# A change to a kernel

A Trainium2 kernel in raw Bass. Each change is traced through the code before it is run; then its result is given, and at the end why.

## The inputs

From the reference program:

~~~python
D_MODEL = 1024
BATCH = 1
SEQ = 256
DEPTH = 1
ROPE_THETA = 10000.0
NORM_EPS = 1e-6
Q_BLOCK = 128
MLA_HEADS = 8
MLA_NOPE_DIM = 64
MLA_ROPE_DIM = 32
MLA_QK_DIM = MLA_NOPE_DIM + MLA_ROPE_DIM
MLA_V_DIM = 64
MLA_Q_LORA = 768
MLA_KV_LORA = 256
MLA_WIDTH = MLA_HEADS * MLA_V_DIM
DIFF_HEADS = 4
DIFF_HEAD_DIM = 64
DIFF_V_DIM = 2 * DIFF_HEAD_DIM
DIFF_WIDTH = DIFF_HEADS * DIFF_V_DIM
N_BRANCHES = 2
IN_WIDTH = MLA_Q_LORA + MLA_KV_LORA + MLA_ROPE_DIM + 3 * DIFF_WIDTH + N_BRANCHES * D_MODEL
N_EXPERTS = 32
TOP_K = 4
D_EXPERT = D_MODEL
SWIGLU_ALPHA = 1.702
SWIGLU_LIMIT = 7.0
kernel_name = 'hybrid_mla_diffattn_gated_moe'
~~~

The reference program's inputs, by name, type and shape:

~~~text
x: float32 [1, 256, 1024]
attn_norm: float32 [1, 1024]
w_in: float32 [1, 1024, 4640]
mla_q_lat_norm: float32 [1, 768]
mla_kv_lat_norm: float32 [1, 256]
mla_w_uq: float32 [1, 768, 768]
mla_w_ukv: float32 [1, 256, 1024]
mla_q_norm: float32 [1, 96]
mla_k_norm: float32 [1, 96]
diff_q_norm: float32 [1, 64]
diff_k_norm: float32 [1, 64]
diff_lambda_q1: float32 [1, 64]
diff_lambda_k1: float32 [1, 64]
diff_lambda_q2: float32 [1, 64]
diff_lambda_k2: float32 [1, 64]
diff_subln: float32 [1, 128]
w_branch_mla: float32 [1, 512, 1024]
w_branch_diff: float32 [1, 512, 1024]
w_out: float32 [1, 1024, 1024]
ffn_norm: float32 [1, 1024]
w_router: float32 [1, 1024, 32]
b_router: float32 [1, 32]
w_mlp1: float32 [1, 32, 1024, 2048]
b_mlp1: float32 [1, 32, 2048]
w_mlp2: float32 [1, 32, 1024, 1024]
b_mlp2: float32 [1, 32, 1024]
~~~

## The kernel

This version passes the check below. Parts that the changes do not touch are left out, as marked.

~~~python
import math
from contextlib import ExitStack
import numpy as np
import concourse.bass as bass
from concourse import mybir
F32 = mybir.dt.float32
F32R = mybir.dt.float32r
I32 = mybir.dt.int32
ALU = mybir.AluOpType
ACT = mybir.ActivationFunctionType
AX = mybir.AxisListType
P = 128
SEQ, D = 256, 1024
NM = SEQ // P
KD = D // P
EPS = 1e-6
HA, NOPE, ROPE_A, VA = 8, 64, 32, 64
QK_A = NOPE + ROPE_A
Q_LORA, KV_LORA = 768, 256
KQ, KKV = Q_LORA // P, KV_LORA // P
HD, DD = 4, 64
SUB, DV = 2 * HD, 2 * DD
WA, WD = HA * VA, HD * DV
LAMBDA_INIT = 0.8 - 0.6 * math.exp(-0.3 * 0)
E, TOP_K, F = 32, 4, D
# ... lines 26 to 28 left out
PAIRS = E // 2
JOBS = ROUNDS * PAIRS
COLS = ROUNDS * E + 2
O_Q, O_KV = 0, Q_LORA
O_DQ = Q_LORA + KV_LORA + ROPE_A
O_DK, O_DV, O_GATE = O_DQ + WD, O_DQ + 2 * WD, O_DQ + 3 * WD
KVW = KV_LORA + ROPE_A
HALF = 512
RING, SLOT = 12, 2048
HEAD_RING = 8
BUFFERS = RING - 1 - HEAD_RING
EXTRA = 4
WIDE = RING + EXTRA
JOB_CHUNKS = 3 * KD
# ... lines 43 to 48 left out
    for c0, n in ((O_Q, Q_LORA // 2), (O_Q + Q_LORA // 2, Q_LORA // 2), (O_KV, KVW), (O_DQ, WD), (O_DK, WD)):
# ... lines 50 to 59 left out
HEAD = head_chunks()
NHEAD = len(HEAD)
# ... lines 62 to 72 left out
def chunk_index(matrix, k, c0):
    return next(n for n, (w, k0, nk, c, _) in enumerate(HEAD) if (w, c) == (matrix, c0) and k0 <= k < k0 + nk)
def build(nc, x, attn_norm, w_in, q_lat_norm, kv_lat_norm, w_uq, w_ukv, q_norm, k_norm, dq_norm, dk_norm,
# ... lines 76 to 78 left out
    with ctx:
# ... lines 80 to 82 left out
        def sem(name):
            if name not in sems:
                sems[name] = ctx.enter_context(nc.semaphore(name))
            return sems[name]
# ... lines 87 to 101 left out
        v3 = lambda t, a: t.rearrange("p (a b) -> p a b", a=a)
        acc = v3(acc_r[:], NM)
# ... lines 104 to 111 left out
        dv, va = v3(v_r[:, 0:NM * WD], NM), v_r[:, NM * WD:].rearrange("p (m h d) -> p m h d", m=NM, h=HA)
# ... lines 113 to 117 left out
        o_b = qkd_r[:, 0:NM * WD].rearrange("p (m h d) -> p m h d", m=NM, h=HD)
        g_ffn = qkd_r[:, NM * WD:NM * WD + D]
        o_bT, o_aT = v3(qka_r[:, 0:HD * SEQ], HD), v3(qka_r[:, HD * SEQ:2 * HD * SEQ], HD)
        merged, t_sb, tT = xn, xn, v3(feat_r[:], KD)
        soft = v3(soft_r[:], 6)
        scored, probs, probsT = soft[:, 0:2], soft[:, 2:4], soft[:, 4:6]
        b1_sb, b2_sb = qkT_r[0:E, 0:2 * F], qkT_r[0:E, 2 * F:2 * F + D]
# ... lines 125 to 128 left out
        pick = qkT_r[0:E, hot_0 + 3 * NM * P:hot_0 + 3 * NM * P + P].rearrange("p (e s) -> p e s", e=2)
# ... lines 130 to 132 left out
        y_sb = soft_r[:, D:2 * D]
# ... lines 134 to 140 left out
        ident, before, ones = sb("ident", P), sb("before", P), sb("ones", P)
# ... lines 142 to 163 left out
        bank = [ctx.enter_context(nc.psum_tensor(f"bank{i}", [P, HALF], F32)) for i in range(8)]
        matrices = {"w_in": w_in, "w_uq": w_uq, "w_ukv": w_ukv, "w_bd": w_bdiff, "w_ba": w_bmla, "w_out": w_out}
        landed = [sem(f"landed{s}") for s in range(WIDE)]
        ring_used = sem("ring_used")
# ... lines 168 to 174 left out
        def split_views(i):
# ... lines 176 to 178 left out
            lo = slot_of(n) * SLOT
# ... lines 180 to 183 left out
        def norm_rotate(eng, name, qk, m, n, width, r, gains, rot, tab0, tmp):
# ... lines 185 to 198 left out
            for dst, x_, by in ((a, x1, cos), (b, x2, sin), (c, x2, cos), (d, x1, sin)):
                tt(dst, x_, by, ALU.mult).then_inc(sem(f"{name}_rotated"), 1)
# ... lines 201 to 205 left out
        def _(sp):
            sp.dma_start(acc[:, 0], x[0:P, :]).then_inc(sem("x_landed0"), 16)
            sp.dma_start(acc[:, 1], x[P:2 * P, :]).then_inc(sem("x_landed1"), 16)
# ... lines 209 to 215 left out
            for n, (name, k0, nk, c0, cols) in enumerate(HEAD):
                if n == 4:
                    sp.dma_start(g_qlat, gain(q_lat_norm, Q_LORA)).then_inc(sem("lat_gain_landed"), 16)
                    sp.dma_start(g_kvlat, gain(kv_lat_norm, KV_LORA)).then_inc(sem("lat_gain_landed"), 16)
                if 6 <= n < 6 + SMALL // 2:
                    for dst, src in small[2 * (n - 6):2 * (n - 6) + 2]:
                        sp.dma_start(dst, src).then_inc(sem("small_landed"), 16)
                if n >= HEAD_RING:
                    sp.wait_ge(ring_used, n - HEAD_RING + 1)
# ... lines 225 to 231 left out
            def load_pair(i, pair, cycle):
                for c in range(JOB_CHUNKS):
                    n = NHEAD + i * JOB_CHUNKS + c
                    if n - NHEAD >= WIDE or not isinstance(cycle, int):
                        sp.wait_ge(ring_used, CYCLE * cycle + n - WIDE + 1)
                    elif n - NHEAD >= EXTRA:
                        sp.wait_ge(ring_used, min(n - EXTRA - HEAD_RING + 1, NHEAD))
                    elif c == 0:
                        sp.wait_ge(sem("ob_diffed"), NM)
                    elif c == 1:
                        sp.wait_ge(sem("valued"), SUB + HA)
                    elif c == 2:
                        sp.wait_ge(sem("o_turned"), 4)
                    else:
                        sp.wait_ge(ring_used, chunk_index("w_ba", 0, HALF) + 1)
                    for a in range(2):
                        if c < 2 * KD:
                            src = w1_v[2 * pair + a, c % KD, :, c // KD]
                            dst = slot(n).rearrange("p (e g n) -> p e g n", e=2, g=2)[:, a]
                        else:
                            src = w2_v[2 * pair + a, c - 2 * KD]
                            dst = slot(n).rearrange("p (e n) -> p e n", e=2)[:, a]
                        sp.dma_start(dst, src).then_inc(landed[slot_of(n)], 16)
            for i in range(2):
                load_pair(i, i, 0)
# ... lines 257 to 262 stand in the diff
                with sp.If(most > r * SLOTS):
# ... lines 264 to 273 stand in the diff
            pool.memset(before[:], 1.0).then_inc(sem("const_set"), 1)
            pool.memset(ones[:], 1.0).then_inc(sem("const_set"), 1)
            pool.memset(mask[:], 0.0).then_inc(sem("const_set"), 1)
# ... lines 277 to 301 left out
        def _(pe):
            def turn(dst, src, rows=P):
                return pe.transpose(dst, src, ident[0:rows, 0:rows])
            def arrive(n):
                pe.wait_ge(landed[slot_of(n)], 32 * lap_of(n))
            def product(banks, left, chunks, cols, kmax):
                for n in chunks:
# ... lines 309 to 311 left out
                    for m in range(NM):
                        for k in range(k0, k0 + nk):
                            mm = pe.matmul(banks[m][:, 0:cols], left[:, k, m * P:(m + 1) * P], w[:, k - k0, :],
                                           start=(k == 0), stop=(k == kmax - 1), skip_group_check=True)
                    mm.then_inc(ring_used, 1)
            def split_part(banks, n, ks, ms=range(NM)):
                _, k0, nk, _, cols = HEAD[n]
                i = SPLIT.index(n)
                pe.wait_ge(sem("lo_ready"), 2 * i + (2 if ks[-1] == k0 + nk - 1 else 1))
                hi, lo = (v3(v, nk) for v in split_views(i))
                for m in ms:
                    for k in ks:
                        for left, right in ((0, hi), (0, lo), (1, hi)):
                            mm = pe.matmul(banks[m][:, 0:cols], featT[left][:, k, m * P:(m + 1) * P], right[:, k - k0, :],
                                           start=(k == 0 and left == 0 and right is hi),
                                           stop=(k == KD - 1 and left == 1), skip_group_check=True)
                if ks[-1] == k0 + nk - 1 and ms[-1] == NM - 1:
                    mm.then_inc(ring_used, 1)
            def split_product(banks, chunks):
                for n in chunks:
                    split_part(banks, n, range(HEAD[n][1], HEAD[n][1] + HEAD[n][2]))
            pe.wait_ge(sem("ident_ready"), 1)
            for m in range(NM):
                pe.wait_ge(sem("xg_ready"), m + 1)
                for k in range(KD):
# ... lines 337 to 343 stand in the diff
                return bank[2 * (u % 4)], bank[2 * (u % 4) + 1]
# ... lines 345 to 351 stand in the diff
            for m in range(NM):
                b = unit(4 + m)
                pe.wait_ge(sem("lat_ready"), 2 * (m + 1))
                for k in range(KQ + KKV):
                    src = qlat[:, m, k * P:(k + 1) * P] if k < KQ else kvlat[:, m, (k - KQ) * P:(k - KQ + 1) * P]
                    mm = turn(b[k // 4][:, (k % 4) * P:(k % 4 + 1) * P], src)
                mm.then_inc(sem("lat_turned"), 1)
            project(6, O_DK)
            bq = unit(7), unit(8)
            pe.wait_ge(sem("unit_copied"), 2 * 6)
            n0 = chunk_index("w_uq", 0, 0)
            HQ = HA * QK_A // 2
            for i in range(KQ // 2):
                arrive(n0 + i)
                w = head_view(n0 + i)
                for h, b in enumerate(bq):
                    for m in range(NM):
                        for k in (2 * i, 2 * i + 1):
                            mm = pe.matmul(b[m][:, 0:HQ], latT[:, k, m * P:(m + 1) * P], w[:, k - 2 * i, h * HQ:(h + 1) * HQ],
                                           start=(k == 0), stop=(k == KQ - 1), skip_group_check=True)
                mm.then_inc(ring_used, 1)
            n0 = chunk_index("w_ukv", 0, 0)
            arrive(n0)
            w = head_view(n0)
            for h in range(2):
                b = unit(9 + h)
                for m in range(NM):
                    for k in range(KKV):
                        mm = pe.matmul(b[m][:], latT[:, KQ + k, m * P:(m + 1) * P], w[:, k, h * HALF:(h + 1) * HALF],
                                       start=(k == 0), stop=(k == KKV - 1), skip_group_check=True)
            mm.then_inc(ring_used, 1)
            for m in range(NM):
                b = unit(11 + m)
                pe.wait_ge(sem("qkd_ready"), 2 * (m + 1))
                for i in range(SUB):
# ... lines 387 to 394 stand in the diff
                b = bank[s % 2]
                for m in range(NM):
                    if s < SUB:
                        lo = DD * (s % 2)
                        q = dqkT[lo:lo + DD, s // 2, m * P:(m + 1) * P]
                        k = dqkT[lo:lo + DD, SUB // 2 + s // 2, 0:(m + 1) * P]
                    else:
                        q = qkaT[0:QK_A, s - SUB, m * P:(m + 1) * P]
                        k = qkaT[0:QK_A, HA + s - SUB, 0:(m + 1) * P]
# ... lines 404 to 409 stand in the diff
                for i in range(3):
                    mm = turn(bank[2 + s % 2][:, i * P:(i + 1) * P], probs[:, s % 2, i * P:(i + 1) * P])
                mm.then_inc(sem("probs_turned"), 1)
            def values(s):
# ... lines 414 to 421 stand in the diff
                    return dv[:, m, (s // 2) * DV:(s // 2 + 1) * DV] if s < SUB else va[:, m, s - SUB, :]
                pT = probsT[:, s % 2]
                pe.matmul(b[:, 0:n], pT[:, 0:P], v_of(0), start=True, stop=True, skip_group_check=True)
                pe.matmul(b[:, n:2 * n], pT[:, P:2 * P], v_of(0), start=True, stop=False, skip_group_check=True)
                pe.matmul(b[:, n:2 * n], pT[:, 2 * P:3 * P], v_of(1), start=False, stop=True, skip_group_check=True)\
                  .then_inc(sem("valued"), 1)
            def gate_part(s, m):
                g, q = s // 4, s % 4
                n = chunk_index("w_in", 0, O_GATE + g * HALF) + q // 2
# ... lines 431 to 439 stand in the diff
                if s < last:
# ... lines 441 to 446 stand in the diff
            pe.wait_ge(sem("headed"), SUB)
            for i in range(HA):
                if i >= 6:
                    pe.wait_ge(sem("qkaT_copied"), i - 5)
                for a in range(2):
                    for m in range(NM):
# ... lines 453 to 468 stand in the diff
            pe.wait_ge(sem("gates_copied"), 8)
            pe.wait_ge(sem("oT_copied"), 2)
            product((bank[6], bank[7]), o_bT, (chunk_index("w_bd", 0, 0),), HALF, 4)
            pe.wait_ge(sem("headed"), HEADS)
            for m in range(NM):
                for i in range(HD):
                    mm = turn(bank[2 + m][:, i * P:(i + 1) * P],
                              o_a[:, m, 2 * i:2 * i + 2, :].rearrange("p a b -> p (a b)"))
                mm.then_inc(sem("o_turned"), 1)
            product((bank[4], bank[5]), o_bT, (chunk_index("w_bd", 0, HALF),), HALF, 4)
            pe.wait_ge(sem("oT_copied"), 4)
            for h in range(2):
                product((bank[2 * h], bank[2 * h + 1]), o_aT, (chunk_index("w_ba", 0, h * HALF),), HALF, 4)
            def turn_half(src, h, done, ready):
                for m in range(NM):
                    pe.wait_ge(ready, 2 * h + m + 1)
                    for i in range(4):
                        k = 4 * h + i
                        mm = turn(bank[4 + 2 * h + m][:, i * P:(i + 1) * P], src[:, m, k * P:(k + 1) * P])
# ... lines 488 to 490 left out
            for h in range(2):
                n = chunk_index("w_out", 0, h * HALF)
                for i in range(2):
                    if h == 0:
                        pe.wait_ge(sem("featT_ready"), 4 + 2 * (i + 1))
# ... lines 496 to 500 left out
            for i in range(2):
                pe.wait_ge(sem("tT_copied"), 2 * (i + 1))
                for q in range(4):
                    k = 4 * i + q
                    mm = pe.matmul(bank[0][q * E:(q + 1) * E, 0:SEQ], wr[:, k, :], tT[:, k, :],
                                   start=(i == 0), stop=(i == 1), skip_group_check=True)
# ... lines 507 to 509 left out
            for m in range(NM):
                mm = pe.matmul(bank[1][:, m * E:(m + 1) * E], partial[:, m * P:(m + 1) * P], fold[:],
                               start=True, stop=True, skip_group_check=True)
            mm.then_inc(sem("logits"), 1)
            pe.wait_ge(sem("chosen"), NM)
            pe.matmul(bank[2][:, 0:E], before[:], chosen_v[:, 0], start=True, stop=True, skip_group_check=True)
            pe.matmul(bank[2][:, E:2 * E], ones[:], chosen_v[:, 0], start=True, stop=False, skip_group_check=True)
            pe.matmul(bank[2][:, E:2 * E], before[:], chosen_v[:, 1], start=False, stop=True, skip_group_check=True)\
              .then_inc(sem("places"), 1)
            def weights_turn():
                for m in range(NM):
                    mm = pe.matmul(bank[3][:, 0:E], ones[:], chosen_v[:, m], start=(m == 0), stop=(m == 1),
                                   skip_group_check=True)
                mm.then_inc(sem("counts"), 1)
                for m in range(NM):
                    mm = turn(bank[2][0:E, SEQ + m * P:SEQ + (m + 1) * P], weight_v[:, m, 0:E])
                mm.then_inc(sem("weights_turned"), 1)
            def gather():
                for k in range(KD):
                    for m in range(NM):
# ... lines 530 to 536 stand in the diff
                return slot(n)
            def turn_act(half):
# ... lines 539 to 561 stand in the diff
                        mm.then_inc(ring_used, 1)
                        if f == 1 and k == 5:
                            pe.wait_ge(sem("act_ready0"), j + 1)
                            turn_act(0)
                for k in range(KD):
                    if k % 4 == 0:
                        pe.wait_ge(sem(f"aT_copied{k // 4}"), j + 1)
                    w = pair_arrive(i, cycle, 2 * KD + k).rearrange("p (e h n) -> p e h n", e=2, h=2)
                    for h in range(2):
                        for e in range(2):
                            mm = pe.matmul(bank[4 + h][e * SLOTS:(e + 1) * SLOTS, :],
                                           aT[k // 4][:, k % 4, e * SLOTS:(e + 1) * SLOTS], w[:, e, h, :],
                                           start=(k == 0), stop=(k == KD - 1), skip_group_check=True)
                    mm.then_inc(ring_used, 1)
                    if k == 2:
                        pe.wait_ge(sem("act_ready1"), j + 1)
                        turn_act(1)
                        pe.wait_ge(sem("gated_ready"), j + 1)
                        for m in range(NM):
                            mm = turn(bank[2][:, m * P:(m + 1) * P], gated[:, m].rearrange("p e s -> p (e s)"))
# ... lines 582 to 587 stand in the diff
                    pe.wait_ge(sem("weightT_copied"), 1)
                    pe.wait_ge(sem("counted"), 1)
                for m in range(NM):
                    for h in range(2):
                        if first:
                            pe.matmul(bank[2 * m + h][:], weightT[:, m * P:(m + 1) * P], b2_sb[:, h * HALF:(h + 1) * HALF],
# ... lines 594 to 601 stand in the diff
            pair(0, 0, first=True)
            pair(1, 0)
            with pe.Fori(1, PAIRS // 2) as j:
# ... lines 605 to 607 left out
            with pe.Fori(1, ROUNDS) as r:
                with pe.If(most > r * SLOTS):
                    with pe.Fori(0, PAIRS // 2) as j:
                        pair(0, r * (PAIRS // 2) + j)
                        pair(1, r * (PAIRS // 2) + j)
        @block.scalar
        def _(act):
            act.dma_start(g_attn, gain(attn_norm, D)).then_inc(sem("gain_landed"), 16)
            act.wait_ge(sem("const_set"), 8)
            for m in range(NM):
                act.wait_ge(sem(f"x_landed{m}"), 16)
                act.activation(qkd_r[:, m * D:(m + 1) * D], acc[:, m], ACT.Square, accum_out=ssq[:, m:m + 1])\
# ... lines 620 to 622 left out
            def split_hi(i):
                n = SPLIT[i]
                act.wait_ge(landed[slot_of(n)], 32 * lap_of(n))
                if i >= BUFFERS:
                    act.wait_ge(ring_used, SPLIT[i - BUFFERS] + 1)
                _, _, nk, _, cols = HEAD[n]
                act.copy(split_views(i)[0], slot(n, nk * cols)).then_inc(sem("hi_ready"), 1)
            for i in range(4):
# ... lines 631 to 637 stand in the diff
                act.activation(dst, bank[2 * (u % 4) + m][:, 0:n], ACT.Copy, scale=rstd[:, m:m + 1])\
                   .then_inc(sem("unit_copied"), 1)
            act.wait_ge(sem("xgT_turned"), 4)
            for u, c0 in enumerate((O_Q, O_Q + Q_LORA // 2, O_KV)):
                split_hi(2 * u + 3)
                act.wait_ge(ring_used, chunk_index("w_in", 4, c0) + 1)
                for m in range(NM):
                    if u < 2:
                        project_copy(u, m, qlat[:, m, u * Q_LORA // 2:(u + 1) * Q_LORA // 2], Q_LORA // 2)
                    else:
                        project_copy(u, m, kvlat[:, m, :], KVW)
                split_hi(2 * u + 4)
            act.wait_ge(sem("unit_copied"), 6)
# ... lines 651 to 658 left out
            split_hi(9)
            act.wait_ge(ring_used, chunk_index("w_in", 4, O_DQ) + 1)
            for m in range(NM):
                project_copy(3, m, qkd[:, m, 0:SUB, :].rearrange("p a b -> p (a b)"), WD)
            for m in range(NM):
                act.wait_ge(sem("lat_turned"), m + 1)
                for i in range(2):
                    act.copy(latT[:, 4 * i:4 * i + 4, m * P:(m + 1) * P], v3(bank[2 * ((4 + m) % 4) + i][:], 4))\
                       .then_inc(sem("unit_copied"), 1)
            split_hi(10)
            split_hi(11)
            act.wait_ge(ring_used, chunk_index("w_in", 4, O_DK) + 1)
            for m in range(NM):
                project_copy(6, m, qkd[:, m, SUB:, :].rearrange("p a b -> p (a b)"), WD)
            act.wait_ge(sem("unit_copied"), 14)
# ... lines 674 to 681 left out
            act.wait_ge(ring_used, chunk_index("w_uq", 4, 0) + 1)
            for i in range(2):
                for m in range(NM):
                    act.copy(qka[:, m, 4 * i:4 * i + 4, :].rearrange("p a b -> p (a b)"),
                             bank[2 * ((7 + i) % 4) + m][:, 0:4 * QK_A]).then_inc(sem("unit_copied"), 1)
            act.wait_ge(ring_used, chunk_index("w_ukv", 0, 0) + 1)
            for i in range(2):
                for m in range(NM):
                    b = bank[2 * ((9 + i) % 4) + m][:].rearrange("p (h d) -> p h d", h=4)
                    act.copy(qka[:, m, HA + 4 * i:HA + 4 * i + 4, 0:NOPE], b[:, :, 0:NOPE]).then_inc(sem("k_copied"), 1)
                    act.copy(va[:, m, 4 * i:4 * i + 4, :], b[:, :, NOPE:]).then_inc(sem("unit_copied"), 1)
            for m in range(NM):
                act.copy(qka[:, m, HA:, NOPE:], kvlat[:, m, KV_LORA:].unsqueeze(1).broadcast_to([P, HA, ROPE_A]))\
                   .then_inc(sem("k_copied"), 1)
            for m in range(NM):
                act.wait_ge(sem("qkd_turned"), m + 1)
                for i in range(2):
                    act.copy(dqkT[:, 4 * i:4 * i + 4, m * P:(m + 1) * P], v3(bank[2 * ((11 + m) % 4) + i][:], 4))\
                       .then_inc(sem("unit_copied"), 1)
            act.wait_ge(sem("k_copied"), 6)
            act.wait_ge(sem("unit_copied"), 22)
# ... lines 703 to 707 left out
            for m in range(NM):
                act.activation(rstd[:, 16 * m + 8:16 * m + 24], ssq[:, 16 * m + 8:16 * m + 24], ACT.Sqrt, bias=eps[:],
                               scale=1.0 / QK_A).then_inc(sem("qka_rooted"), 1)
# ... lines 711 to 719 stand in the diff
                    act.wait_ge(sem("probs_turned"), s - 1)
                for m in range(NM):
                    c = slice(0, P) if m == 0 else slice(P, 3 * P)
                    act.activation(probs[:, s % 2, c], scored[:, s % 2, c], ACT.Exp, bias=nmax[:, 2 * s + m:2 * s + m + 1],
                                   accum_out=sums[:, 2 * s + m:2 * s + m + 1]).then_inc(sem("exped"), 1)
            def probsT_copy(s):
# ... lines 726 to 728 left out
                act.copy(probsT[:, s % 2], bank[2 + s % 2][:, 0:3 * P]).then_inc(sem("probsT_copied"), 1)
            def gates_copy(s):
                if s % 4 == 3:
                    g = s // 4
                    act.wait_ge(ring_used, chunk_index("w_in", 4, O_GATE + g * HALF) + 1)
                    for m in range(NM):
                        act.activation(gates[:, m, g * HALF:(g + 1) * HALF], bank[6 + m][:], ACT.Copy,
                                       scale=rstd[:, m:m + 1]).then_inc(sem("gates_copied"), 1)
            act.wait_ge(sem("lat_ready"), 4)
            for lo, hi in ((0, SUB), (SUB, SUB + HA)):
                if lo:
                    for i in range(HA):
                        act.wait_ge(sem("qka_turned"), i + 1)
                        act.copy(qkaT[0:QK_A, 2 * i:2 * i + 2, :], v3(bank[i % 6][0:QK_A, :], 2)).then_inc(sem("qkaT_copied"), 1)
# ... lines 743 to 750 stand in the diff
                            split_hi(14 + s // 2)
                    if s == SUB + 1:
                        for m in range(NM):
                            act.wait_ge(sem("ob_diffed"), m + 1)
                            act.activation(tok_r[:, m * WD:(m + 1) * WD], o_b[:, m].rearrange("p a b -> p (a b)"),
                                           ACT.Square).then_inc(sem("ob_squared"), 1)
                    if s == SUB + 3:
                        act.wait_ge(sem("ob_summed"), NM)
                        act.activation(ssq[:, 40:40 + 2 * HD], ssq[:, 40:40 + 2 * HD], ACT.Sqrt, bias=eps[:],
                                       scale=1.0 / DV).then_inc(sem("ob_rooted"), 1)
            act.wait_ge(sem("scores"), SUB + HA)
            act.dma_start(b1_sb, b1).then_inc(sem("bias_landed"), 16)
# ... lines 763 to 774 stand in the diff
            oT_copy(2)
            oT_copy(3)
            split_hi(22)
            for i in range(4):
                h, m = i // 2, i % 2
                act.wait_ge(sem("merged_turned"), i + 1)
                act.copy(featT[0][:, 4 * h:4 * h + 4, m * P:(m + 1) * P], v3(bank[4 + i][:], 4))\
                   .then_inc(sem("featT_hi"), 1)
            split_hi(23)
            for h in range(2):
                for m in range(NM):
                    act.wait_ge(sem("h_ready"), 2 * h + m + 1)
                    act.activation(gate_r[:, (2 * h + m) * HALF:(2 * h + m + 1) * HALF], acc[:, m, h * HALF:(h + 1) * HALF],
                                   ACT.Square, accum_out=ssq[:, 50 + 2 * h + m:51 + 2 * h + m]).then_inc(sem("h_squared"), 1)
            for i in range(4):
                h, m = i // 2, i % 2
                act.wait_ge(sem("t_turned"), i + 1)
                act.copy(tT[:, 4 * h:4 * h + 4, m * P:(m + 1) * P], v3(bank[4 + i][:], 4)).then_inc(sem("tT_copied"), 1)
            act.wait_ge(sem("h_summed"), 1)
# ... lines 794 to 804 stand in the diff
            def pair(j, first=False):
                for f in range(2):
                    act.wait_ge(sem(f"glu_ready{f}"), j + 1)
                    act.activation(sig[:, f], glu[:, f], ACT.Sigmoid, scale=ALPHA).then_inc(sem(f"sig_ready{f}"), 1)
                    act.wait_ge(sem(f"act_turned{f}"), j + 1)
                    act.wait_ge(ring_used, JOB_CHUNKS * j + NHEAD)
                    act.copy(aT[f], v3(bank[6 + f][:], 4)).then_inc(sem(f"aT_copied{f}"), 1)
                act.wait_ge(sem("gated_turned"), j + 1)
                if not first:
                    act.wait_ge(sem("scattered"), 4 * j)
                else:
                    act.wait_ge(sem("weights_turned"), 1)
# ... lines 817 to 827 stand in the diff
            act.wait_ge(sem("counted"), 1)
            most = act.value_load(fullest_i[0:1, 0:1], min_val=0, max_val=SEQ)
            with act.Fori(1, ROUNDS) as r:
                with act.If(most > r * SLOTS):
                    with act.Fori(0, PAIRS) as p_:
                        pair(r * PAIRS + p_)
        @block.vector
        def _(dve):
# ... lines 836 to 843 left out
            for m in range(NM):
                dve.wait_ge(sem(f"x_landed{m}"), 16)
                tt(xn[:, m], acc[:, m], g_attn, ALU.mult).then_inc(sem("xg_ready"), 1)
            def split_lo(i, halves=(0, 1)):
                n = SPLIT[i]
                _, _, nk, _, cols = HEAD[n]
                hi, lo = split_views(i)
                dve.wait_ge(sem("hi_ready"), i + 1)
                for a in halves:
                    c = slice(a * nk * cols // 2, (a + 1) * nk * cols // 2)
                    tt(lo[:, c], slot(n, nk * cols)[:, c], hi[:, c], ALU.subtract).then_inc(sem("lo_ready"), 1)
            def turned_lo(i, k, m, b, before):
                dve.wait_ge(sem("featT_hi"), before + i + 1)
                c = slice(m * P, (m + 1) * P)
                tt(featT[1][:, k:k + 4, c], v3(bank[b][:], 4), featT[0][:, k:k + 4, c], ALU.subtract)\
# ... lines 859 to 865 stand in the diff
                split_lo(i)
            dve.wait_ge(sem("small_landed"), 16 * SMALL)
            link(tt(scratch_m[:, 0:2 * DD], lam_in[:, 0:2 * DD], lam_in[:, 2 * DD:], ALU.mult))
            dve.tensor_reduce(lam[:, 0:2], v3(scratch_m[:, 0:2 * DD], 2), AX.X, ALU.add).then_inc(sem("lambda_summed"), 1)
# ... lines 870 to 876 left out
            for i in range(9, 12):
                split_lo(i)
            for m in range(NM):
                dve.wait_ge(sem("qkd_squared"), m + 1)
                dve.tensor_reduce(ssq[:, 8 + 16 * m:24 + 16 * m], v3(tok_r[:, m * D:(m + 1) * D], 2 * SUB), AX.X, ALU.add)\
# ... lines 882 to 888 left out
            split_lo(12)
# ... lines 890 to 893 left out
            def scale_mask(s):
                dve.wait_ge(sem("scores"), s + 1)
                if s >= 2:
                    dve.wait_ge(sem("exped"), 2 * (s - 1))
                scale = DD ** -0.5 if s < SUB else QK_A ** -0.5
                stt(scored[:, s % 2], bank[s % 2][:, 0:3 * P], scale, mask[:], ALU.mult, ALU.add).then_inc(sem("scored"), 1)
                dve.wait_ge(sem("scored"), s + 1)
# ... lines 901 to 904 left out
            def head_out(s):
                dve.wait_ge(sem("exped"), 2 * (s + 1))
# ... lines 907 to 909 left out
                dst = o_raw[:, :, s, :] if s < SUB else o_a[:, :, s - SUB, :]
# ... lines 911 to 930 left out
            def diff_piece(s):
# ... lines 932 to 942 left out
                elif s in (SUB + 4, SUB + 5):
# ... lines 944 to 947 left out
                    r = rstd[:, 40 + HD * m:40 + HD * (m + 1)].unsqueeze(2).broadcast_to([P, HD, DV])
                    link(tt(o_b[:, m], o_b[:, m], r, ALU.mult))
                    tt(o_b[:, m], o_b[:, m], g_sub[:].unsqueeze(1).broadcast_to([P, HD, DV]), ALU.mult)\
                        .then_inc(sem("ob_ready"), 1)
            for s in range(SUB, SUB + HA + 1):
                if s < SUB + HA:
                    scale_mask(s)
                if s >= SUB + 1:
                    split_lo(14 + (s - 1) // 2, ((s - 1) % 2,))
                    head_out(s - 1)
                diff_piece(s)
            def gate(name, h, g0, b0):
                dve.wait_ge(ring_used, chunk_index(name, 0, h * HALF) + 1)
                for m in range(NM):
                    g = gates[:, m, g0 + h * HALF:g0 + (h + 1) * HALF]
# ... lines 963 to 966 left out
            for h in range(2):
                gate("w_ba", h, 0, 2 * h)
                dve.wait_ge(sem("branch_gated"), 6 + 2 * h)
                for m in range(NM):
# ... lines 971 to 979 stand in the diff
            for h in range(2):
                dve.wait_ge(ring_used, chunk_index("w_out", 4, h * HALF) + 1)
                c = slice(h * HALF, (h + 1) * HALF)
                for m in range(NM):
                    tt(acc[:, m, c], bank[2 * h + m][:], acc[:, m, c], ALU.add).then_inc(sem("h_ready"), 1)
                for m in range(NM):
                    dve.wait_ge(sem("h_ready"), 2 * h + m + 1)
                    tt(t_sb[:, m, c], acc[:, m, c], g_ffn[:, c], ALU.mult).then_inc(sem("hg_ready"), 1)
# ... lines 988 to 994 left out
            dve.wait_ge(sem("scores"), SUB + HA)
            dve.tensor_copy(pick, eye32[:, 0:2].unsqueeze(2).broadcast_to([E, 2, SLOTS])).then_inc(sem("pick_ready"), 1)
# ... lines 997 to 1022 left out
            ins.then_inc(sem("onehot_ready"), 1)
# ... lines 1024 to 1033 left out
            def picks(j):
                return dve.tensor_copy(pick, spread(eye32[:, bass.ds(2 * j, 2)], E))
            def pair(j, first=False):
                dve.wait_ge(sem("onehot_ready"), j + 1)
                if first:
                    dve.wait_ge(sem("weights_ready"), NM)
                else:
                    dve.wait_ge(sem("gated_turned"), j)
# ... lines 1042 to 1048 stand in the diff
                    dve.wait_ge(ring_used, JOB_CHUNKS * j + NHEAD + KD * (f + 1))
                    if not first:
                        dve.wait_ge(sem(f"act_turned{f}"), j)
# ... lines 1052 to 1058 left out
                    tt(act_out[:, f], lin[:, f], sig[:, f], ALU.mult).then_inc(sem(f"act_ready{f}"), 1)
                picks(j + 1).then_inc(sem("pick_ready"), 1)
                if first:
# ... lines 1062 to 1067 stand in the diff
                    a = acc[:, m, h * HALF:(h + 1) * HALF]
                    tt(a, bank[i][:], a, ALU.add).then_inc(sem("acc_added"), 1)
            pair(0, first=True)
# ... lines 1071 to 1078 left out
            with dve.Fori(1, PAIRS) as j:
                pair(j)
            dve.wait_ge(sem("acc_added"), 4 * PAIRS)
# ... lines 1082 to 1092 stand in the diff
    cols = []
    for dim in (ROPE_A, DD):
        inv = (1.0 / (np.float32(10000.0) ** (np.arange(0, dim, 2, dtype=np.float32) / np.float32(dim)))).astype(np.float32)
# ... lines 1096 to 1099 left out
_INS = ['x', 'attn_norm', 'w_in', 'mla_q_lat_norm', 'mla_kv_lat_norm', 'mla_w_uq', 'mla_w_ukv', 'mla_q_norm',
# ... lines 1101 to 1116 left out
~~~

## The check

Each version is built for the chip and then run in the instruction-level simulator with its race detector on. The run must end, and the outputs must be finite and agree with the reference within bounds. A version can fail by a data race, a semaphore race, a deadlock, NaN or inf, wrong values, a read of memory that it has not written, or a refusal by the build. The simulator fills memory that was never written with NaN and refuses most reads of bytes that still belong to an earlier tile.

## Change 1, to the kernel above

~~~diff
--- before.py
+++ after.py
@@ -257,6 +257,11 @@
             with sp.Fori(1, PAIRS // 2) as j:
                 for i in range(2):
                     load_pair(i, 2 * j + i, j)
+            for i in range(2 * NM):
+                m, c = i // 2, slice((i % 2) * HALF, (i % 2 + 1) * HALF)
+                sp.wait_ge(sem("acc_added"), 4 * (PAIRS - 1) + i + 1)
+                sp.dma_start(out[m * P:(m + 1) * P, c], acc[:, m, c]).then_inc(sem("stored"), 16)
+            sp.wait_ge(sem("stored"), 16 * 2 * NM)
             sp.wait_ge(sem("counted"), 1)
             most = sp.value_load(fullest_i[0:1, 0:1], min_val=0, max_val=SEQ)
             with sp.Fori(1, ROUNDS) as r:
@@ -264,10 +269,11 @@
                     with sp.Fori(0, PAIRS // 2) as j:
                         for i in range(2):
                             load_pair(i, 2 * j + i, r * (PAIRS // 2) + j)
-            sp.wait_ge(sem("finished"), 1)
-            for m in range(NM):
-                sp.dma_start(out[m * P:(m + 1) * P, :], acc[:, m]).then_inc(sem("stored"), 16)
-            sp.wait_ge(sem("stored"), 16 * NM)
+                    sp.wait_ge(sem("rounds_added"), r)
+                    for m in range(NM):
+                        sp.dma_start(out[m * P:(m + 1) * P, :], acc[:, m]).then_inc(sem("stored"), 16)
+                    sp.wait_ge(sem("stored"), 16 * 2 * NM + 16 * NM * r)
+                    sp.sem_inc(sem("rounds_stored"), 1)
         @block.gpsimd
         def _(pool):
             pool.memset(ident[:], 0.0).then_inc(sem("const_set"), 1)
@@ -337,7 +343,6 @@
                     mm = turn(bank[2 * m + k // 4][:, (k % 4) * P:(k % 4 + 1) * P], xn[:, m, k * P:(k + 1) * P])
                     if k % 4 == 3:
                         mm.then_inc(sem("xgT_turned"), 1)
-            pe.wait_ge(sem("featT_ready"), 4)
             def unit(u):
                 if u >= 4:
                     pe.wait_ge(sem("unit_copied"), 2 * (u - 3))
@@ -345,7 +350,10 @@
             def project(u, c0):
                 i = chunk_index("w_in", 0, c0)
                 split_product(unit(u), (i, i + 1))
-            project(0, O_Q)
+            for m in range(NM):
+                pe.wait_ge(sem("featT_ready"), 2 * (m + 1))
+                split_part(unit(0), 0, range(KD // 2), (m,))
+            split_part(unit(0), 1, range(KD // 2, KD))
             project(1, O_Q + Q_LORA // 2)
             project(2, O_KV)
             project(3, O_DQ)
@@ -387,8 +395,6 @@
                     mm = turn(b[i // 4][:, (i % 4) * P:(i % 4 + 1) * P],
                               qkd[:, m, 2 * i:2 * i + 2, :].rearrange("p a b -> p (a b)"))
                 mm.then_inc(sem("qkd_turned"), 1)
-            project(13, O_DV)
-            pe.wait_ge(sem("unit_copied"), 2 * 13)
             def scores(s):
                 if s >= 2:
                     pe.wait_ge(sem("scored"), s - 1)
@@ -404,6 +410,8 @@
                     mm = pe.matmul(b[:, m * P:(2 * m + 1) * P], q, k, start=(m == 0), stop=True, skip_group_check=True)
                 mm.then_inc(sem("scores"), 1)
             def probs_turn(s):
+                if s == 0:
+                    pe.wait_ge(sem("unit_copied"), 2 * 14)
                 pe.wait_ge(sem("exped"), 2 * (s + 1))
                 if s >= 2:
                     pe.wait_ge(sem("probsT_copied"), s - 1)
@@ -414,8 +422,6 @@
                 pe.wait_ge(sem("probsT_copied"), s + 1)
                 if s >= 2:
                     pe.wait_ge(sem("headed"), s - 1)
-                if s == 0:
-                    pe.wait_ge(sem("unit_copied"), 2 * 14)
                 n = DV if s < SUB else VA
                 b = bank[4 + s % 2]
                 def v_of(m):
@@ -431,9 +437,19 @@
                 if q == 0 and m == 0 and g >= 1:
                     pe.wait_ge(sem("gates_copied"), 2 * g)
                 split_part((bank[6], bank[7]), n, (2 * q, 2 * q + 1), (m,))
+            HEADS = SUB + HA
+            def o_b_turn(m):
+                pe.wait_ge(sem("ob_ready"), m + 1)
+                pe.wait_ge(sem("scored"), HEADS - 1 + m)
+                for i in range(HD):
+                    mm = turn(bank[m][:, i * P:(i + 1) * P], o_b[:, m, i, :])
+                mm.then_inc(sem("o_turned"), 1)
             def step(s, first, last):
                 if s < last:
-                    scores(s)
+                    if s > 0:
+                        scores(s)
+                    if s == HEADS - 1:
+                        o_b_turn(0)
                     gate_part(s, 0)
                 if s > first:
                     probs_turn(s - 1)
@@ -441,6 +457,11 @@
                     gate_part(s, 1)
                 if s > first:
                     values(s - 1)
+            n0 = chunk_index("w_in", 0, O_DV)
+            split_part(unit(13), n0, range(KD // 2))
+            pe.wait_ge(sem("unit_copied"), 2 * 13)
+            scores(0)
+            split_part(unit(13), n0 + 1, range(KD // 2, KD))
             for s in range(SUB + 1):
                 step(s, 0, SUB)
             pe.wait_ge(sem("qka_ready"), 2 * NM)
@@ -453,16 +474,8 @@
                         mm = turn(bank[i % 6][0:QK_A, (2 * a + m) * P:(2 * a + m + 1) * P], qka[:, m, 2 * i + a, :])
                 mm.then_inc(sem("qka_turned"), 1)
             pe.wait_ge(sem("qkaT_copied"), HA)
-            HEADS = SUB + HA
             for s in range(SUB, HEADS):
                 step(s, SUB, HEADS)
-            def o_b_turn(m):
-                pe.wait_ge(sem("ob_ready"), m + 1)
-                pe.wait_ge(sem("scored"), HEADS - 1 + m)
-                for i in range(HD):
-                    mm = turn(bank[m][:, i * P:(i + 1) * P], o_b[:, m, i, :])
-                mm.then_inc(sem("o_turned"), 1)
-            o_b_turn(0)
             probs_turn(HEADS - 1)
             o_b_turn(1)
             values(HEADS - 1)
@@ -530,7 +543,8 @@
                         mm = pe.matmul(bank[6 + k // 4][:, (k % 4) * P:(k % 4 + 1) * P], t_sb[:, m, k * P:(k + 1) * P],
                                        onehot[:, m].rearrange("p e s -> p (e s)"),
                                        start=(m == 0), stop=(m == 1), skip_group_check=True)
-                mm.then_inc(sem("gathered"), 1)
+                    if k % 4 == 3:
+                        mm.then_inc(sem("gathered"), 1)
             def pair_arrive(i, cycle, c):
                 n = NHEAD + i * JOB_CHUNKS + c
                 pe.wait_ge(landed[slot_of(n)], 32 * (CYCLE // WIDE) * cycle + 32 * lap_of(n))
@@ -539,23 +553,24 @@
                 for c in range(4):
                     mm = turn(bank[6 + half][:, c * P:(c + 1) * P], act_out[:, half, c * P:(c + 1) * P])
                 mm.then_inc(sem(f"act_turned{half}"), 1)
+            def start_u(f, j):
+                pe.wait_ge(sem("pick_ready"), j + 1)
+                for g in range(2):
+                    c0 = g * F + f * HALF
+                    pe.matmul(bank[2 * f + g][:], pick.rearrange("p e s -> p (e s)"), b1_sb[:, c0:c0 + HALF],
+                              start=True, stop=False, skip_group_check=True)
             def pair(i, cycle, first=False):
                 j = 2 * cycle + i
-                pe.wait_ge(sem("xT_copied"), 2 * j + 2)
-                pe.wait_ge(sem("pick_ready"), j + 1)
                 for f in range(2):
-                    ug, ul = bank[2 * f], bank[2 * f + 1]
-                    if not first:
-                        pe.wait_ge(sem("acc_added"), 4 * j - 2 + 2 * f)
-                    else:
-                        pe.wait_ge(sem("bias_landed"), 32)
-                    for g, b in enumerate((ug, ul)):
-                        c0 = g * F + f * HALF
-                        pe.matmul(b[:], pick.rearrange("p e s -> p (e s)"), b1_sb[:, c0:c0 + HALF],
-                                  start=True, stop=False, skip_group_check=True)
+                    if not (first and f == 0):
+                        if not first:
+                            pe.wait_ge(sem("acc_added"), 4 * j - 2 + 2 * f)
+                        start_u(f, j)
                     for k in range(KD):
+                        if f == 0 and k % 4 == 0:
+                            pe.wait_ge(sem("xT_copied"), 2 * j + k // 4 + 1)
                         w = pair_arrive(i, cycle, f * KD + k).rearrange("p (e g n) -> p e g n", e=2, g=2)
-                        for g, b in enumerate((ug, ul)):
+                        for g, b in enumerate((bank[2 * f], bank[2 * f + 1])):
                             for e in range(2):
                                 mm = pe.matmul(b[e * SLOTS:(e + 1) * SLOTS, :], xT[:, k, e * SLOTS:(e + 1) * SLOTS],
                                                w[:, e, g, :], start=False, stop=(k == KD - 1), skip_group_check=True)
@@ -582,6 +597,9 @@
                         mm.then_inc(sem("gated_turned"), 1)
                         if first:
                             weights_turn()
+                    if k == 5:
+                        pe.wait_ge(sem("onehot_ready"), j + 2)
+                        gather()
                 pe.wait_ge(sem("y_copied"), 2 * j + 2)
                 pe.wait_ge(sem("gatedT_copied"), j + 1)
                 if first:
@@ -594,8 +612,8 @@
                                       start=True, stop=False, skip_group_check=True)
                         pe.matmul(bank[2 * m + h][:], gatedT[:, m * P:(m + 1) * P], y_sb[:, h * HALF:(h + 1) * HALF],
                                   start=not first, stop=True, skip_group_check=True).then_inc(sem("scattered"), 1)
-                pe.wait_ge(sem("onehot_ready"), j + 2)
-                gather()
+            pe.wait_ge(sem("bias_landed"), 32)
+            start_u(0, 0)
             pe.wait_ge(sem("onehot_ready"), 1)
             pe.wait_ge(sem("t_scaled"), 2)
             gather()
@@ -631,7 +649,9 @@
                 act.wait_ge(sem("xgT_turned"), i + 1)
                 act.copy(featT[0][:, 4 * (i % 2):4 * (i % 2) + 4, (i // 2) * P:(i // 2 + 1) * P], v3(bank[i][:], 4))\
                    .then_inc(sem("featT_hi"), 1)
-            for i in range(BUFFERS):
+                if i == 1:
+                    split_hi(0)
+            for i in range(1, BUFFERS):
                 split_hi(i)
             act.wait_ge(sem("x_inverted"), 1)
             def project_copy(u, m, dst, n):
@@ -711,9 +731,10 @@
             act.wait_ge(sem("lambda_summed"), 1)
             act.activation(lam[:, 2:4], lam[:, 0:2], ACT.Exp).then_inc(sem("lambda_exped"), 1)
             split_hi(13)
-            act.wait_ge(ring_used, chunk_index("w_in", 4, O_DV) + 1)
-            for m in range(NM):
-                project_copy(13, m, dv[:, m], WD)
+            def oT_copy(i):
+                act.wait_ge(sem("o_turned"), i + 1)
+                dst = o_bT if i < 2 else o_aT
+                act.copy(dst[:, :, (i % 2) * P:(i % 2 + 1) * P], v3(bank[i][:], 4)).then_inc(sem("oT_copied"), 1)
             def exps(s):
                 act.wait_ge(sem("maxed"), 2 * (s + 1))
                 if s >= 2:
@@ -743,8 +764,14 @@
                 for s in range(lo, hi + 1):
                     if s < hi:
                         exps(s)
+                    if s == 0:
+                        act.wait_ge(ring_used, chunk_index("w_in", 4, O_DV) + 1)
+                        for m in range(NM):
+                            project_copy(13, m, dv[:, m], WD)
                     if s - 1 >= lo:
                         probsT_copy(s - 1)
+                    if s >= SUB + HA - 1 and lo:
+                        oT_copy(s - (SUB + HA - 1))
                     if s < hi:
                         gates_copy(s)
                         if s % 2 == 0:
@@ -763,12 +790,6 @@
             act.dma_start(b2_sb, b2).then_inc(sem("bias_landed"), 16)
             act.wait_ge(sem("qkd_turned"), NM)
             act.dma_start(g_ffn, gain(ffn_norm, D)).then_inc(sem("ffn_gain_landed"), 16)
-            def oT_copy(i):
-                act.wait_ge(sem("o_turned"), i + 1)
-                dst = o_bT if i < 2 else o_aT
-                act.copy(dst[:, :, (i % 2) * P:(i % 2 + 1) * P], v3(bank[i][:], 4)).then_inc(sem("oT_copied"), 1)
-            oT_copy(0)
-            oT_copy(1)
             act.wait_ge(sem("gates_copied"), 8)
             for m in range(NM):
                 act.activation(gates[:, m], gates[:, m], ACT.Sigmoid).then_inc(sem("gates_ready"), 1)
@@ -794,11 +815,11 @@
             act.activation(ssq[:, 54:56], ssq[:, 54:56], ACT.Sqrt, bias=eps[:], scale=1.0 / D).then_inc(sem("h_rooted"), 1)
             act.wait_ge(sem("partials"), 1)
             act.copy(partial[:], bank[0][:, 0:SEQ]).then_inc(sem("partial_copied"), 1)
-            def xT_copy():
+            def xT_copy(j):
                 for i in range(2):
+                    act.wait_ge(sem("gathered"), 2 * j + i + 1)
                     act.copy(xT[:, 4 * i:4 * i + 4, :], v3(bank[6 + i][:], 4)).then_inc(sem("xT_copied"), 1)
-            act.wait_ge(sem("gathered"), 1)
-            xT_copy()
+            xT_copy(0)
             for m in range(NM):
                 act.wait_ge(sem("top_negated"), m + 1)
                 act.activation(expd_v[:, m], logit_v[:, m, 0:E], ACT.Exp, bias=negtop[:, m:m + 1]).then_inc(sem("router_exped"), 1)
@@ -817,11 +838,9 @@
                 act.copy(gatedT, bank[2][:, 0:SEQ]).then_inc(sem("gatedT_copied"), 1)
                 if first:
                     act.copy(weightT[:], bank[2][0:E, SEQ:]).then_inc(sem("weightT_copied"), 1)
+                xT_copy(j + 1)
                 act.wait_ge(ring_used, JOB_CHUNKS * j + NHEAD + JOB_CHUNKS)
-                for h in range(2):
-                    act.copy(y_sb[:, h * HALF:(h + 1) * HALF], bank[4 + h][:]).then_inc(sem("y_copied"), 1)
-                act.wait_ge(sem("gathered"), j + 2)
-                xT_copy()
+                act.copy(y_sb[:, 0:HALF], bank[4][:]).then_inc(sem("y_copied"), 1)
             pair(0, first=True)
             with act.Fori(1, PAIRS) as j:
                 pair(j)
@@ -859,7 +878,8 @@
                     .then_inc(sem("featT_ready"), 1)
             for i in range(4):
                 turned_lo(i, 4 * (i % 2), i // 2, i, 0)
-            split_lo(0)
+                if i == 1:
+                    split_lo(0)
             dve.wait_ge(sem("x_rooted"), 1)
             dve.reciprocal(rstd[:, 0:NM], ssq[:, 0:NM]).then_inc(sem("x_inverted"), 1)
             for i in range(1, 9):
@@ -971,9 +991,10 @@
                     c = slice(h * HALF, (h + 1) * HALF)
                     tt(merged[:, m, c], gates[:, m, c], gates[:, m, D + c.start:D + c.stop], ALU.add)\
                         .then_inc(sem("merged_ready"), 1)
-            split_lo(22)
             for i in range(4):
                 turned_lo(i, 4 * (i // 2), i % 2, 4 + i, 4)
+                if i == 1:
+                    split_lo(22)
             split_lo(23)
             dve.wait_ge(sem("ffn_gain_landed"), 16)
             dve.wait_ge(sem("merged_turned"), 4)
@@ -1042,7 +1063,7 @@
                 for m in range(NM):
                     ins = tt(gated[:, m], onehot[:, m], spread(weight_v[:, m, bass.ds(2 * j, 2)]), ALU.mult)
                 ins.then_inc(sem("gated_ready"), 1)
-                dve.wait_ge(sem("gathered"), j + 1)
+                dve.wait_ge(sem("gathered"), 2 * j + 2)
                 dve.wait_ge(sem("gated_ready"), j + 1)
                 onehots(j + 1).then_inc(sem("onehot_ready"), 1)
                 for f in range(2):
@@ -1062,6 +1083,8 @@
                     dve.wait_ge(sem("counts"), 1)
                     link(dve.tensor_reduce(fullest[:, 0:1], bank[3][:, 0:E], AX.X, ALU.max))
                     dve.tensor_copy(fullest_i[:], fullest[:, 0:1]).then_inc(sem("counted"), 1)
+                dve.wait_ge(ring_used, JOB_CHUNKS * j + NHEAD + JOB_CHUNKS)
+                dve.tensor_copy(y_sb[:, HALF:], bank[5][:]).then_inc(sem("y_copied"), 1)
                 for i in range(2 * NM):
                     m, h = i // 2, i % 2
                     dve.wait_ge(sem("scattered"), 4 * j + i + 1)
@@ -1082,11 +1105,12 @@
             most = dve.value_load(fullest_i[0:1, 0:1], min_val=0, max_val=SEQ)
             with dve.Fori(1, ROUNDS) as r:
                 with dve.If(most > r * SLOTS):
+                    dve.wait_ge(sem("stored"), 16 * 2 * NM + 16 * NM * (r - 1))
+                    dve.sem_inc(sem("rounds_begun"), 1)
                     with dve.Fori(0, PAIRS) as p_:
                         pair(r * PAIRS + p_)
                     dve.wait_ge(sem("acc_added"), 4 * PAIRS * (r + 1))
                     dve.sem_inc(sem("rounds_added"), 1)
-            dve.sem_inc(sem("finished"), 1)
 TABLES = 5
 SMALL = 12
 def rope_tables():
~~~

### Trace

1. Hunks in order.
- SP: four stores of `acc` halves after `acc_added`. Each round stores again, with `stored`, `rounds_added`, `rounds_stored`.
- PE: chunk 0 of `project(0)` is split by m; `featT_ready` waits change.
- PE: `project(13)` is cut in two around `scores(0)`; the `2 * 14` wait moves to `probs_turn(0)`.
- PE: `o_b_turn(0)` moves into step 15 (bank 0, `o_turned`).
- PE: `gathered` rises by 2 per gather; gather moves to down-phase k == 5; `start_u` is new.
- ACT: `split_hi(0)` is earlier, unit 13 is copied after `exps(0)`, `oT_copy(0/1)` join the loop, `xT_copy(j)` moves, and only the bank 4 half of y is copied.
- DVE: `split_lo(0)` is earlier and `split_lo(22)` later, `gathered` waits double, bank 5 is copied to `y_sb`, and rounds wait on `stored`.

2. Opening projection. Can PE write bank 0 while it is still read? The input transposes for m=0 sit in banks 0 and 1, for m=1 in banks 2 and 3. `featT_ready >= 2` follows `turned_lo` 0 and 1, each after its ACT copy, so both readers have left banks 0 and 1. The m=0 product writes bank 0. The m=1 product writes bank 1 after 4. `project(1)` uses banks 2 and 3, also after 4. In `split_part`, ks ends at 3, so it waits for `lo_ready` 2. DVE emits that after `turned_lo(1)` and `hi_ready` 1, which ACT posts after its second copy. Neither needs the new PE work. `ms[-1] == NM - 1` holds only for (1,), so `ring_used` rises once for chunk 0. Both halves of k for m=0 are in featT by count 2. Closed.

3. Unit 13, banks 2 and 3. The `unit_copied` total by hand: units 0 to 3 give 8, lat 12, unit 6 14, uq 18, ukv 22, qkd 26, unit 13 28. `scores(0)` comes after 26, so unit 12's banks 0 and 1 are empty and dqkT is complete. Does its `start=True` disturb unit 13's partial sum? The Trainium skill's PSUM page limits the clear to the bank containing the output; bank 0 is not 2 or 3. Closed.

4. Does ACT deadlock there? `split_hi(13)` waits for `ring_used` at SPLIT[10]+1. The split calls put DV at SPLIT 10 and 11: five two-chunk projections precede it, and gates follow at 12. The first DV part ends its own chunk and increments before `scores(0)`. `exps(0)` then needs `scores` 1, already issued by PE. The second DV part needs `lo_ready` 24 from `split_lo(11)`, earlier on DVE. ACT then copies dv, giving 28, and `probs_turn(0)` writes bank 2 only after that. `values(0)` follows on PE, so dv is ready and banks 4 and 5 were emptied at 22. `split_hi(14)` waits for DV's second chunk, also done. `step(0)` skips the second `scores(0)`; `step(8)` still calls `scores(8)`.

5. Step 15. `scores(15)` uses bank 1. `o_b_turn(0)` waits for `scored >= 15`, meaning DVE has read bank 0 for s=14. `ob_ready` comes from `diff_piece` 12 and 13, which need only earlier heads. ACT at s=15 runs `exps(15)`, `probsT_copy(14)`, then `oT_copy(0)`. PE issued the o turn before `probs_turn(14)`, so nothing circles. At s=16, `probs_turn(15)` precedes `o_b_turn(1)`, matching `probsT_copy(15)` then `oT_copy(1)`. o_bT overlies qka_r, whose PE reads ended before `qkaT_copied` 8. `o_turned` keeps its order of four. Closed.

6. Early `start_u(0, 0)` writes banks 0 and 1. Bank 0 held partials; the logits product reads ACT's `partial`, copied from it. Bank 1 held logits, and PE has waited for `chosen` NM before the places product. The chosen masks for both m derive from those logits. The exact DVE reads are in lines left out, and no printed line reads bank 1 afterwards; router exp reads `logit_v`. `bias_landed` 32 and `pick_ready` 1 cover both operands. The gather starts only in banks 6 and 7, so the biases stay accumulable.

7. Gather at k == 5. Counts: initial gather 2, pair 0 4, pair j 2j+4. ACT's `xT_copy(j+1)` asks 2j+3 and 2j+4, and DVE asks 2j+2 before `onehots(j+1)`. All agree for j=0, 1 and 15. Are banks 6 and 7 free at k == 5? PE waited for `aT_copied0` at k=0 and `aT_copied1` at k=4, so yes. xT is overwritten after `gathered`, behind all xT matmuls of pair j in PE order; the Trainium skill says matmuls complete in program order. In pair j+1, k=0 waits for 2j+3 and k=4 for 2j+4, so bank 6 is drained before `turn_act(0)`. `onehot_ready` j+2 is posted before DVE's f loop, so PE's stop at k == 5 ends. Closing the last pair adds no new index beyond those already formed there.

8. `y_copied` now has two incrementing engines. Could a later increment satisfy a wait meant for another? PE waits for 2j+2, the sum of everything issued. Next-pair increments need `ring_used` of pair j+1, which PE reaches only afterwards. The y halves and banks 4 and 5 are disjoint per engine. Old scatter reads of `y_sb` precede the `ring_used` count. DVE reads PSUM legally, with one input. DVE's new wait comes after `picks` and, for pair 0, `counts`, which PE posts at k == 2; PE needs nothing further of DVE before k == 7. ACT's `xT_copy(j+1)` precedes its ring wait and depends on k == 5 only. No cycle.

9. `start_u` for later pairs: f=0 waits for 4j-2, clearing banks 0 and 1 of pair j-1; f=1 waits for 4j, clearing banks 2 and 3. `pick` for j+1 is rewritten after `ring_used` of f=1's products, past both bias matmuls.

10. Stores. SP waits for 60+i+1, i=0..3; (m, half) matches DVE's order. `stored` 64 is the full count of four DMAs, so all landed. Round r has DVE wait for 64+32(r-1), exactly what was issued, before touching acc; SP waits for `rounds_added` r before storing. Repeated writes to `out` are ordered by `stored`. `rounds_begun` and `rounds_stored` have no printed waiter. SP's delay of round loads blocks nobody, since PE's first 16 pairs already have their weights.

11. `split_lo(0)` and `split_lo(22)` keep their sequence in `lo_ready`; `split_hi(22)` precedes the `featT_hi` copies on ACT, so DVE cannot stall in a circle.

12. No fault is found. The riskiest new access is `start_u(0, 0)` into banks 0 and 1, closed by `pe.wait_ge(sem("chosen"), NM)` together with `partial_copied`. Next is the shared `y_copied`, closed by the full-sum wait. The remaining doubt lies in left-out readers of bank 1 and in aliases. The forecast is a pass.

Verdict before the run: it passes the check (chance of passing: 87 in 100).

### Result

The version passed the check.

## Why change 1 passed

A near version failed with a data race:

~~~text
PsumBankConflict: PSUM bank conflict (core 0): PE WRITE(bank2) and the earlier Activation READ(bank2) both use PSUM bank 2, partitions 0-31, and nothing orders them: the earlier instruction is Activation instruction #72 and engine PE is only synchronized with Activation instructions through #71.
Prior Instruction I-4089 : ACT Activation wait:S[ring_used]>=16 out=[dt.float32@v_r_set:[[2048, 128], [1, 512]]] in=[dt.float32@bank2_set:[[512, 128], [1, 512]], 0, dt.float32@rstd_set:[[64, 128], [1, 1]], 0] func=ActivationFunctionType.Copy  update:S[unit_copied]++1
[cut]
~~~

From that version to this one:

~~~diff
--- before.py
+++ after.py
@@ -274,4 +274,5 @@
                         sp.dma_start(out[m * P:(m + 1) * P, :], acc[:, m]).then_inc(sem("stored"), 16)
                     sp.wait_ge(sem("stored"), 16 * 2 * NM + 16 * NM * r)
+                    sp.sem_inc(sem("rounds_stored"), 1)
         @block.gpsimd
         def _(pool):
@@ -410,4 +411,6 @@
                 mm.then_inc(sem("scores"), 1)
             def probs_turn(s):
+                if s == 0:
+                    pe.wait_ge(sem("unit_copied"), 2 * 14)
                 pe.wait_ge(sem("exped"), 2 * (s + 1))
                 if s >= 2:
@@ -420,6 +423,4 @@
                 if s >= 2:
                     pe.wait_ge(sem("headed"), s - 1)
-                if s == 0:
-                    pe.wait_ge(sem("unit_copied"), 2 * 14)
                 n = DV if s < SUB else VA
                 b = bank[4 + s % 2]
@@ -1106,4 +1107,5 @@
                 with dve.If(most > r * SLOTS):
                     dve.wait_ge(sem("stored"), 16 * 2 * NM + 16 * NM * (r - 1))
+                    dve.sem_inc(sem("rounds_begun"), 1)
                     with dve.Fori(0, PAIRS) as p_:
                         pair(r * PAIRS + p_)
~~~

The easiest place to break is bank 2 at the first head. Unit 13 occupies banks 2 and 3 (`2 * (13 % 4)`), and `probs_turn(0)` transposes into `bank[2 + s % 2]`, which is bank 2.

In the kernel before the change, ACT issued `project_copy(13, ...)` before `exps(0)`, so PE's `exped` wait also covered the bank 2 read. The change puts the copy after `exps(0)`. `exped` at 2 now says nothing about it. The line that keeps the order is `pe.wait_ge(sem("unit_copied"), 2 * 14)`, now in `probs_turn(0)`. The count by hand is 8, 12, 14, 18, 22, 26, 28, so 28 includes both unit 13 copies.

In the near version that wait stood in `values(0)`, which follows `probs_turn(0)` on PE. Its message names an Activation Copy from `bank2_set` to `v_r_set` that increments `unit_copied`, with PE synchronized only through #71 while the copy is #72. That fits the copy for m=0. The PE write is likely the first transpose of `probs_turn(0)`, and #71 likely the second exp; neither is named.

The deciding rule, from the message and the Trainium skill's PSUM page, is that two engines using one bank and quadrant must be ordered.

On a chip. No chip run of this version is shown, and a pass in the simulator leaves that open.

The trace in hindsight. The forecast was right. Step 4 decided it: it places the dv copies at 28 and `probs_turn(0)` in bank 2 "only after that", which is the order the near version lacked. It did not say that `exped` had stopped covering the copy, and step 12 named `start_u(0, 0)` as the riskiest access instead.

Step 6 rested on left-out DVE readers of bank 1, and step 12 admits doubt about those and the aliases. The pass settles these for the simulator's run only. Whether extra rounds ran is not shown, so step 10's round stores stay argued from the code.

To carry over. When a PSUM evacuation is moved behind an instruction that used to follow it on its engine, check every later writer of that bank: a wait on that instruction's semaphore no longer covers the evacuation. A wait that covers the evacuation, such as one on its own count, must come before the first such write.
